# A change to a kernel

A Trainium2 kernel in Tile for eight cores. Each change is traced through the code before it is run; then its result is given, and at the end why.

## The inputs

From the reference program:

~~~python
D_MODEL = 2048
BATCH = 1
SEQ = 512
DEPTH = 2
N_META = 16
N_MIXERS = 2
EPS = 1e-6
A_INNER = 2 * D_MODEL
A_HEADS = 8
A_HEAD_IN = A_INNER // A_HEADS
A_DV = A_HEAD_IN
A_DQK = A_HEAD_IN // 2
A_CONV = 4
A_CHUNK = 64
B_HEAD_DIM = 128
B_HEADS = D_MODEL // B_HEAD_DIM
B_INNER = B_HEADS * B_HEAD_DIM
B_QBLOCK = 128
N_A = (DEPTH + 1) // 2
N_B = DEPTH // 2
kernel_name = 'hybrid_mlstm_fox_meta'
_drawn_inputs = setup_float32
def setup_float32(seed: int = 0) -> dict:
    key = jax.random.key(0)
    ks = jax.random.split(key, 24)
    nrm = jax.random.normal
    f32 = jnp.float32
    x = nrm(ks[0], (BATCH, SEQ, D_MODEL), f32)
    meta_tokens = nrm(ks[1], (N_META, D_MODEL), f32)
    a_norm = 1.0 + 0.02 * nrm(ks[2], (N_A, D_MODEL), f32)
    a_w_in = nrm(ks[3], (N_A, D_MODEL, 3 * A_INNER), f32) * D_MODEL ** -0.5
    a_conv_w = nrm(ks[4], (N_A, A_CONV, A_INNER), f32) * A_CONV ** -0.5
    a_conv_b = 0.02 * nrm(ks[5], (N_A, A_INNER), f32)
    a_w_q = nrm(ks[6], (N_A, A_HEADS, A_HEAD_IN, A_DQK), f32) * A_HEAD_IN ** -0.5
    a_w_k = nrm(ks[7], (N_A, A_HEADS, A_HEAD_IN, A_DQK), f32) * A_HEAD_IN ** -0.5
    a_w_v = nrm(ks[8], (N_A, A_HEADS, A_HEAD_IN, A_DV), f32) * A_HEAD_IN ** -0.5
    gate_in = 2 * A_HEADS * A_DQK + A_HEADS * A_DV
    a_w_gate = nrm(ks[9], (N_A, gate_in, 2 * A_HEADS), f32) * gate_in ** -0.5
    b_in = 0.1 * nrm(ks[10], (N_A, A_HEADS), f32)
    b_fg = jnp.linspace(3.0, 6.0, A_HEADS, dtype=f32)[None, :] + 0.1 * nrm(ks[11], (N_A, A_HEADS), f32)
    a_b_gate = jnp.concatenate([b_in, b_fg], axis=-1)
    a_head_norm = 1.0 + 0.02 * nrm(ks[12], (N_A, A_INNER), f32)
    a_skip = 1.0 + 0.02 * nrm(ks[13], (N_A, A_INNER), f32)
    a_w_out = nrm(ks[14], (N_A, A_INNER, D_MODEL), f32) * A_INNER ** -0.5
    b_norm = 1.0 + 0.02 * nrm(ks[15], (N_B, D_MODEL), f32)
    b_w_in = nrm(ks[16], (N_B, D_MODEL, 4 * B_INNER + B_HEADS), f32) * D_MODEL ** -0.5
    b_b_f = 3.0 + 0.5 * nrm(ks[17], (N_B, B_HEADS), f32)
    b_q_norm = 1.0 + 0.02 * nrm(ks[18], (N_B, B_HEAD_DIM), f32)
    b_k_norm = 1.0 + 0.02 * nrm(ks[19], (N_B, B_HEAD_DIM), f32)
    b_w_out = nrm(ks[20], (N_B, B_INNER, D_MODEL), f32) * B_INNER ** -0.5
    final_norm = 1.0 + 0.02 * nrm(ks[21], (D_MODEL,), f32)
    return {'x': x, 'meta_tokens': meta_tokens,
            'a_norm': a_norm, 'a_w_in': a_w_in, 'a_conv_w': a_conv_w, 'a_conv_b': a_conv_b,
            'a_w_q': a_w_q, 'a_w_k': a_w_k, 'a_w_v': a_w_v, 'a_w_gate': a_w_gate, 'a_b_gate': a_b_gate,
            'a_head_norm': a_head_norm, 'a_skip': a_skip, 'a_w_out': a_w_out,
            'b_norm': b_norm, 'b_w_in': b_w_in, 'b_b_f': b_b_f, 'b_q_norm': b_q_norm,
            'b_k_norm': b_k_norm, 'b_w_out': b_w_out, 'final_norm': final_norm}
def setup_float32(seed=0):
    import zlib
    import numpy as np
    out = dict(_drawn_inputs(seed))
    spreads = {}
    factors = {'a_conv_b': 3.274,
     'a_head_norm': 5.773,
     'a_skip': 8.0,
     'b_norm': 8.0,
     'b_q_norm': 8.0,
     'b_k_norm': 8.0,
     'final_norm': 2.764}
    for name, (base, spread) in spreads.items():
        noise = np.random.default_rng([zlib.crc32(name.encode()), seed]).standard_normal(out[name].shape)
        drawn = base * np.exp(spread * noise) if base else spread * noise
        out[name] = __import__('jax').numpy.asarray(drawn.astype(out[name].dtype))
    for name, factor in factors.items():
        out[name] = (out[name] * factor).astype(out[name].dtype)
    return out
def setup_inputs():
    return {k: jnp.asarray(v).astype(jnp.bfloat16) for k, v in setup_float32(0).items()}
~~~

## The kernel

This version passes the check below. Parts that the changes do not touch are left out, as marked.

~~~python
import math
from concourse import bass, mybir
F32 = mybir.dt.float32
BF = mybir.dt.bfloat16
FH = mybir.dt.float16
ACT = mybir.ActivationFunctionType
ALU = mybir.AluOpType
GROUPS = [list(range(8))]
CORES = ("core_a", "core_b", "hbm")
N_META = 16
EPS = 1e-6
BIG = 1e30
T0 = [0, 272]
NT = [272, 256]
SG = [[(0, 128), (128, 128), (256, 16)], [(0, 128), (128, 128)]]
# ... lines 16 to 32 left out
def kernel(tc, ins, outs):
# ... lines 34 to 46 left out
    ):
        V, S, G, PE, SP = nc.vector, nc.scalar, nc.gpsimd, nc.tensor, nc.sync
        def t272():
            return tp.tile([128, 272], F32, name="s272", bufs=4)
        def t2():
            return tp.tile([128, 2, 272], F32, name="t2", bufs=3)
        def mm_bank():
            return pmm.tile([128, 512], F32, name="mm")
        def sm_bank():
            return ptr.tile([128, 512], F32, name="tr")
# ... lines 57 to 59 left out
        SP.dma_start(out=xs[:, 1, :], in_=x[0, 112:240, cs])
        SP.dma_start(out=xs[16:128, 0, :], in_=x[0, 0:112, cs])
        cs_s = bass.ds(S.partition_id() * 256, 256)
        S.dma_start(out=xs[0:16, 0, :], in_=meta[:, cs_s])
        S.dma_start(out=xs[0:16, 2, :], in_=x[0, 240:256, cs_s])
        SP.dma_start(out=xs[:, 3:5, :], in_=x[0, 256:512, cs].rearrange("(g p) f -> p g f", p=128))
# ... lines 66 to 68 left out
        id_b = cp.tile([128, 128], BF, name="id_b")
# ... lines 70 to 72 left out
        cw = [smallf[:, 16 + 4 * j:20 + 4 * j] for j in range(4)]
        cb = smallf[:, 32:36]
        hn = smallf[:, 36:40]
# ... lines 76 to 96 left out
        def use_small2():
            V.tensor_copy(smallf[:, 36:50], small[:, 36:50])
            V.scalar_tensor_tensor(qkw[:], smallf[:, 46:47], float(128 ** -0.5), smallf[:, 47:48], op0=ALU.mult, op1=ALU.mult)
        def wtile(name, k, f, tag=None):
            return wp.tile([128, k, f], BF, name=name, tag=tag or name)
# ... lines 102 to 114 left out
        mask_ts = cp.tile([128, 128], F32, name="mask_ts")
# ... lines 116 to 131 left out
        wA = [wtile(f"wA{i}", 16, 512, tag=f"T{i}") for i in range(3)]
# ... lines 133 to 151 left out
        fng = wp.tile([128, 256], BF, name="fng")
        wBt = [None, None]
        def load_wB(which):
            wBt[which] = wtile(f"wB{which}", 16, 512, tag=("T0", "T3")[which])
            for i, off in enumerate(((0, 2048), (4096, 6160))[which]):
                SP.dma_start(out=wBt[which][:, :, 256 * i:256 * i + 256], in_=wbi[:, bass.ds(pid * 256 + off, 256)].rearrange("(k p) f -> p k f", p=128))
        def wBs(w, k, a0, n):
            return wBt[w // 2][:, k, 256 * (w % 2) + a0:256 * (w % 2) + a0 + n]
        def load_rest():
# ... lines 161 to 167 left out
            SP.dma_start(out=gwr[:, 2:4, :], in_=wg[bass.ds(pid * 256 + 2048, 256), :].rearrange("(k p) f -> p k f", p=128))
            SP.dma_start(out=gwr[:, 4:8, :], in_=wg[bass.ds(pid * 512 + 4096, 512), :].rearrange("(k p) f -> p k f", p=128))
            SP.dma_start(
                out=bgb[:],
                in_=ins["a_b_gate"][0, :].rearrange("(a s) -> s a", a=2)[bass.ds(pid, 1), :].rearrange("s a -> (s a)").partition_broadcast(128),
                allow_slow_non_contiguous=True,
            )
            for c in range(2):
                SP.dma_start(out=wo[:, 16 * c:16 * c + 16, :], in_=ins["a_w_out"][0, 2048 * c:2048 * c + 2048, :].rearrange("(k p) f -> p k f", p=128))
            SP.dma_start(out=wfr[:], in_=wbi[bass.ds(pid * 256, 256), 6144:6160].rearrange("(k p) f -> p k f", p=128))
            SP.dma_start(out=fng[:], in_=ins["final_norm"][:].partition_broadcast(128))
            load_wB(1)
        bg = cp.tile([128, 2], F32, name="bg")
        gw = wp.tile([128, 8, 16], FH, name="gw")
        gwv = wp.tile([128, 4, 16], BF, name="gwv")
        def prep_gate():
            V.tensor_copy(
                gw[:, 0:4, :].rearrange("p k (s a) -> p k s a", a=2),
                gwr[:, 0:4, :].rearrange("p k (a s) -> p k s a", a=2),
            )
            V.tensor_copy(
                gwv[:].rearrange("p k (s a) -> p k s a", a=2),
                gwr[:, 4:8, :].rearrange("p k (a s) -> p k s a", a=2),
# ... lines 191 to 203 stand in the diff
                    PE.matmul(ps[:, et * 16:et * 16 + 16], wvT[:, dt, et * 128:et * 128 + 128], gwv[:, dt, :], start=dt == 0, stop=dt == 3)
            V.tensor_copy(gw[:, 4:8, :].rearrange("p k f -> p (k f)"), ps[:, 0:64])
        def rsqrt_ip(dst, src, scale=1.0, bias=None):
            S.activation(dst, src, ACT.Ln, bias=bias if bias is not None else 0.0, scale=scale)
            S.activation(dst, dst, ACT.Exp, scale=-0.5)
        def sigmoid_from(dst, tmp, src_f32):
            S.activation(tmp, src_f32, ACT.Exp, scale=-1.0)
            S.activation(tmp, tmp, ACT.Ln, bias=onec[:])
            S.activation(dst, tmp, ACT.Exp, scale=-1.0)
        def logsig(dst, src, bias_ap, n):
            t = t272()
            S.activation(t[:, 0:n], src, ACT.Abs, bias=bias_ap)
            S.activation(t[:, 0:n], t[:, 0:n], ACT.Exp, scale=-1.0)
            S.activation(t[:, 0:n], t[:, 0:n], ACT.Ln, bias=onec[:])
            V.tensor_scalar(dst, src, bias_ap, 0.0, op0=ALU.add, op1=ALU.min)
            V.tensor_tensor(dst, dst, t[:, 0:n], op=ALU.subtract)
        def diag_cols(dst, src, n):
            for i in range(n):
                scr = tp.tile([128, 128], F32, name="dg", bufs=3)
                V.tensor_tensor_reduce(out=scr[:], in0=src[:, 128 * i:128 * i + 128], in1=id_f[:], scale=1.0, scalar=0.0,
                                       op0=ALU.mult, op1=ALU.add, accum_out=dst[:, i:i + 1])
        xT = [None, None]
        xm, qT, kT, vA, acol, xc = [None] * 2, [None] * 2, [None] * 2, [None] * 2, [None] * 2, [None] * 2
        Bc, Mc, em, yg, so, sz = [None] * 2, [None] * 2, [None] * 2, [None] * 2, [None] * 2, [None] * 2
# ... lines 228 to 232 left out
        def a_xT(h):
            N = NT[h]
            if h == 0:
                V.memset(stx[:], 1.0)
                for g in range(5):
                    r = xt_rows[g]
                    scr = tp.tile([128, 256], BF, name="b272", bufs=5)
# ... lines 240 to 243 left out
                ps = ptr.tile([128, 1024], BF, name="tr")
# ... lines 245 to 252 left out
            xT[h] = ap.tile([128, 16, N], FH, name="xT", tag=f"xT{h}")
            outs_ = [xT[h][:], stxg[:]] if h == 0 else [xT[h][:]]
            with tc.collective(replica_groups=GROUPS, shared_outs=outs_, sems=len(outs_)) as cc:
                if h == 0:
                    inc1 = cc.remote_dma_broadcast_einops(stxg[:], stx[:], remote_sem=cc.sems[1], repeat="R p f -> S p R f")
                inc = cc.remote_dma_broadcast_einops(xT[h][:], xo[:, :, 0:N], remote_sem=cc.sems[0], repeat="R p t f -> S p (R t) f")
                cc.wait_inc(cc.sems[0], inc, acquire=[xT[h][:]])
                if h == 0:
                    cc.wait_inc(cc.sems[1], inc1, acquire=[stxg[:]])
        def a_rstd():
# ... lines 263 to 265 left out
            for h in range(2):
                ps = sm_bank()
                o = 0
                for g in tg[h]:
                    r = xt_rows[g]
                    dg = tp.tile([128, 128], F32, name="dg", bufs=3)
                    V.tensor_scalar(dg[0:r, 0:r], id_f[0:r, 0:r], ssq[0:r, g:g + 1], None, op0=ALU.mult)
                    PE.matmul(ps[:, o:o + r], ones_f[0:r, 0:128], dg[0:r, 0:r], start=True, stop=True)
                    o += r
                S.copy(rs_bc[:, T0[h]:T0[h] + NT[h]], ps[:, 0:NT[h]])
        def rs(h):
            return rs_bc[:, T0[h]:T0[h] + NT[h]]
        def a_xm_init(h):
            N, P = NT[h], NP[h]
            xm[h] = ap.tile([128, 4, 3 + 384], FH, name=f"xm{h}")
            if h == 0:
                V.memset(xm[h][:, :, 0:3], 0.0)
                V.memset(xm[h][:, :, 3 + N:3 + P], 0.0)
            xc[h] = ap.tile([128, 4, 272], FH, name=f"xc{h}")
            kT[h] = ap.tile([128, 2, 384], FH, name=f"kT{h}")
            qT[h] = ap.tile([128, 2, 272], FH, name=f"qT{h}")
            if P > N:
                V.memset(kT[h][:, :, N:P], 0.0)
            vA[h] = ap.tile([128, len(SG[h]), 512], FH, name=f"vA{h}")
# ... lines 290 to 301 stand in the diff
            V.tensor_copy(xm[1][:, :, 0:3], xm[0][:, :, 272:275])
        def a_xm_f(h, f):
            N = NT[h]
            ps = mm_bank()
# ... lines 306 to 340 stand in the diff
                for d in range(2):
                    ps = mm_bank()
                    for e in range(4):
                        PE.matmul(ps[:, 0:N], w_[:, e, d * 128:d * 128 + 128], xc[h][:, e, 0:N], start=e == 0, stop=e == 3)
                    S.copy(dst[:, d, 0:N], ps[:, 0:N])
        gr = [None] * 2
        def a_gates_send(h):
            N = NT[h]
            ps = sm_bank()
            srcs = [(4 + e, xm[h][:, e, 3:3 + N]) for e in range(4)]
            srcs += [(0, qT[h][:, 0, 0:N]), (1, qT[h][:, 1, 0:N]), (2, kT[h][:, 0, 0:N]), (3, kT[h][:, 1, 0:N])]
            for i, (c, r) in enumerate(srcs):
                PE.matmul(ps[0:16, 0:N], gw[:, c, :], r, start=i == 0, stop=i == 7)
            gs = ap.tile([16, 272], F32, name="gs", tag="den")
            V.tensor_copy(gs[:, 0:N], ps[0:16, 0:N])
            gr[h] = ap.tile([16, 272], F32, name=f"gr{h}")
            with tc.collective(replica_groups=GROUPS, shared_outs=[gr[h][:, 0:N]], sems=1) as cc:
                inc = cc.remote_dma_broadcast_einops(gr[h][:, 0:N], gs[:, 0:N], remote_sem=cc.sems[0], rearrange="R (S a) f -> S (R a) f")
                cc.wait_inc(cc.sems[0], inc, acquire=[gr[h][:, 0:N]])
        def a_v1(h, i):
            ps = mm_bank()
            for e in range(4):
                PE.matmul(ps[:, :], xm[h][:, e, 3 + 128 * i:3 + 128 * i + 128], wv[:, e, :], start=e == 0, stop=e == 3)
            S.copy(vA[h][:, i, :], ps[:, :])
        def a_gates_recv(h):
            N, P = NT[h], NP[h]
            ig = ap.tile([128, 384], F32, name="ig")
            lf = t272()
            psf, psi = sm_bank(), sm_bank()
            PE.matmul(psf[:, 0:N], sel2[:, 1, :], gr[h][:, 0:N], start=True, stop=True)
            PE.matmul(psi[:, 0:N], sel2[:, 0, :], gr[h][:, 0:N], start=True, stop=True)
            logsig(lf[:, 0:N], psf[:, 0:N], bg[:, 1:2], N)
            Bc[h] = ap.tile([128, 272], F32, name=f"Bc{h}")
            Mc[h] = ap.tile([128, 272], F32, name=f"Mc{h}")
            V.tensor_tensor_scan(Bc[h][:, 0:N], ones_f[:, 0:N], lf[:, 0:N], 0.0 if h == 0 else Bc[0][:, 271:272], op0=ALU.mult, op1=ALU.add)
            if P > N:
                V.memset(ig[:, N:P], 0.0)
            V.scalar_tensor_tensor(ig[:, 0:N], psi[:, 0:N], bg[:, 0:1], Bc[h][:, 0:N], op0=ALU.add, op1=ALU.subtract)
            V.tensor_tensor_scan(Mc[h][:, 0:N], ig[:, 0:N], ig[:, 0:N], 0.0 if h == 0 else Mc[0][:, 271:272], op0=ALU.max, op1=ALU.max)
            acol[h] = ap.tile([128, 4], F32, name=f"acol{h}")
            diag_cols(acol[h], ig, len(SG[h]))
# ... lines 382 to 388 left out
        def a_scores(h, gi):
            N = NT[h]
            if gi == 0:
                wts[h] = ap.tile([128, 5, 272], FH, name="wt")
            hh, i, s0, tl, diag = mix_groups(h)[gi]
            ps = sm_bank()
            for d in range(2):
                PE.matmul(ps[:, tl:N], kT[hh][:, d, s0:s0 + 128], qT[h][:, d, tl:N], start=d == 0, stop=d == 1)
            D = t272()
            lo = tl
            if diag:
                wd = min(128, N - tl)
                mk = tp.tile([128, 128], F32, name="dg", bufs=3)
                V.tensor_tensor(mk[:, 0:wd], Mc[h][:, tl:tl + wd], mask_st[:, 0:wd], op=ALU.add)
                S.activation(D[:, tl:tl + wd], mk[:, 0:wd], ACT.Exp, bias=acol[hh][:, i:i + 1], scale=-1.0)
                lo = tl + wd
            if lo < N:
                S.activation(D[:, lo:N], Mc[h][:, lo:N], ACT.Exp, bias=acol[hh][:, i:i + 1], scale=-1.0)
            V.scalar_tensor_tensor(wts[h][:, gi, tl:N], ps[:, tl:N], 0.0625, D[:, tl:N], op0=ALU.mult, op1=ALU.mult)
        us, dens = [None] * 2, [None] * 2
        def a_num(h):
# ... lines 410 to 412 left out
            em_ = ap.tile([128, 272], F32, name="em")
# ... lines 414 to 417 left out
            us[h] = u
            sq = [tp.tile([128, 272], BF, name="b272", bufs=5) for _ in range(4)]
            for dt in range(4):
                ps = mm_bank()
                for gi, (hh, i, s0, tl, diag) in enumerate(glist):
                    PE.matmul(ps[:, tl:N], vA[hh][:, i, dt * 128:dt * 128 + 128], wt[:, gi, tl:N], start=gi == 0, stop=gi == len(glist) - 1, skip_group_check=True)
                V.tensor_tensor(u[:, dt, 0:N], ps[:, 0:N], so[h][:, dt, 0:N], op=ALU.mult)
                S.activation(sq[dt][:, 0:N], u[:, dt, 0:N], ACT.Square)
            psd = sm_bank()
            for gi, (hh, i, s0, tl, diag) in enumerate(glist):
                PE.matmul(psd[:, tl:N], ones_b[:], wt[:, gi, tl:N], start=gi == 0, stop=gi == len(glist) - 1, skip_group_check=True)
            den = ap.tile([128, 272], F32, name="den")
            S.activation(den[:, 0:N], psd[:, 0:N], ACT.Square, scale=float(EPS ** 0.5))
            V.tensor_tensor(den[:, 0:N], den[:, 0:N], em_[:, 0:N], op=ALU.max)
            dens[h] = (den, sq)
        def a_fin(h):
            N = NT[h]
            den, sq = dens[h]
            u = us[h]
            pss = sm_bank()
            for dt in range(4):
                PE.matmul(pss[:, 0:N], ones_b[:], sq[dt][:, 0:N], start=dt == 0, stop=dt == 3)
# ... lines 440 to 451 stand in the diff
                inc = cc.remote_dma_broadcast_einops(yg[h][:], y[:, :, 0:N], remote_sem=cc.sems[0], repeat="R p t f -> S p (R t) f")
                cc.wait_inc(cc.sems[0], inc, acquire=[yg[h][:]])
        hg, hTs, aux, hws, hss = [None] * 2, [None] * 2, [None] * 2, [None] * 2, [None] * 2
        def a_out(h, j):
            N = NT[h]
# ... lines 457 to 463 stand in the diff
            for g in tg[h]:
                r = xt_rows[g]
                PE.matmul(ps[:, o:o + r], xs[0:r, g, j * 128:j * 128 + 128], id_b[0:r, 0:r], start=o == 0, stop=False, skip_group_check=True)
                o += r
            for k in range(32):
                PE.matmul(ps[:, 0:N], wo[:, k, j * 128:j * 128 + 128], yg[h][:, k, :], start=False, stop=k == 31, skip_group_check=True)
            V.tensor_scalar(hw[:, j, :], ps[:, 0:N], g_b[:, j:j + 1], None, op0=ALU.mult)
            S.activation(hs[:, j, :], ps[:, 0:N], ACT.Square)
            S.copy(hT[:, j, :], ps[:, 0:N])
        def a_out_send(h):
            N = NT[h]
            hw, hs = hws[h], hss[h]
            ps = sm_bank()
            for j in range(2):
                PE.matmul(ps[0:24, 0:N], wf24[:, j].rearrange("p s a -> p (s a)"), hw[:, j, :], start=j == 0, stop=False)
            for j in range(2):
                PE.matmul(ps[0:24, 0:N], ss24[:].rearrange("p s a -> p (s a)"), hs[:, j, :], start=False, stop=j == 1)
            ax = ap.tile([24, N], F32, name="ax", tag="den")
            V.tensor_copy(ax[:], ps[0:24, 0:N])
            hg[h] = ap.tile([128, 16, N], FH, name=f"hg{h}", tag=f"xT{h}")
            aux[h] = ap.tile([24, N], F32, name=f"aux{h}", tag=f"gr{h}")
            with tc.collective(replica_groups=GROUPS, shared_outs=[hg[h][:], aux[h][:]], sems=2) as cc:
                i1 = cc.remote_dma_broadcast_einops(hg[h][:], hw[:], remote_sem=cc.sems[1], repeat="R p t f -> S p (R t) f")
                i0 = cc.remote_dma_broadcast_einops(aux[h][:], ax[:], remote_sem=cc.sems[0], rearrange="R (S a) f -> S (R a) f")
                cc.wait_inc(cc.sems[1], i1, acquire=[hg[h][:]])
                cc.wait_inc(cc.sems[0], i0, acquire=[aux[h][:]])
        kB, vB, qB, zB, r2c = [None] * 2, [None] * 2, [None] * 2, [None] * 2, [None] * 2
        msbs, r2s = [None] * 2, [None] * 2
        def b_aux(h):
# ... lines 493 to 506 left out
            qB[h] = ap.tile([128, 2, 256], FH, name=f"qB{h}", tag=f"qT{h}")
            kB[h] = ap.tile([128, 2, 272], FH, name=f"kB{h}", tag=f"kT{h}")
            vB[h] = ap.tile([128, len(SG[h]), 256], BF, name=f"vB{h}", tag=f"xm{h}")
            zB[h] = ap.tile([128, 2, 256], BF, name=f"zB{h}", tag=f"so{h}")
# ... lines 511 to 535 left out
        def b_qkn(h, which, st_):
            N = NT[h]
            q0 = N - 256
            o, n = (0, N) if which == 1 else (q0, 256)
            pss, sqs = st_
            r = t2()[:, :, 0:n]
            for a in range(2):
                ps2 = sm_bank()
                PE.matmul(ps2[:, 0:n], ones_b[:], sqs[a][:, 0:n], start=True, stop=True)
                V.scalar_tensor_tensor(r[:, a, :], ps2[:, 0:n], 1.0 / 128, msbs[h][:, o:o + n], op0=ALU.mult, op1=ALU.add)
            rsqrt_ip(r, r)
            for a in range(2):
                if which == 1:
                    V.scalar_tensor_tensor(kB[h][:, a, 0:n], pss[a][:, 0:n], qkw[:], r[:, a, :], op0=ALU.mult, op1=ALU.mult)
                else:
                    V.tensor_tensor(qB[h][:, a, :], pss[a][:, 0:n], r[:, a, :], op=ALU.mult)
        def b_v(h):
            for i, (s0, sn) in enumerate(SG[h]):
                ps = mm_bank()
                for k in range(16):
                    PE.matmul(ps[0:sn, 0:256], hg[h][:, k, s0:s0 + sn], wBs(2, k, 0, 256), start=k == 0, stop=k == 15)
                S.activation(vB[h][0:sn, i, :], ps[0:sn, 0:256], ACT.Copy, scale=r2c[h][0:sn, i:i + 1])
        def b_z(h):
            N = NT[h]
            q0 = N - 256
            pr = t2()[:, :, 0:256]
            for a in range(2):
                ps = mm_bank()
                for k in range(16):
                    PE.matmul(ps[:, 0:256], wBs(3, k, a * 128, 128), hg[h][:, k, q0:N], start=k == 0, stop=k == 15)
                V.tensor_tensor(pr[:, a, :], ps[:, 0:256], r2s[h][:, q0:N], op=ALU.mult)
            sg = t2()[:, :, 0:256]
# ... lines 568 to 639 stand in the diff
            ps = mm_bank()
            for j in range(2):
# ... lines 642 to 724 stand in the diff
            b_qkn(0, 1, st_)
            b_v(0)
# ... lines 727 to 769 stand in the diff
~~~

## The check

Each version is built for the chip and then run in the instruction-level simulator with its race detector on. The run must end, and the outputs must be finite and agree with the reference within bounds. A version can fail by a data race, a semaphore race, a deadlock, NaN or inf, wrong values, a read of memory that it has not written, or a refusal by the build. The simulator fills memory that was never written with NaN and refuses most reads of bytes that still belong to an earlier tile. Tile gives a tile its slot at its first write; tiles of one tag take their slots in the order in which the code first writes them, while other ready work may be reordered; a deadlock over slots is found when the kernel is built.

## Change 1, to the kernel above

~~~diff
--- before.py
+++ after.py
@@ -191,13 +191,17 @@
             )
             V.tensor_copy(bg[:], bgb[:])
             V.tensor_copy(wf24[:, :, :, 0:2], wfr[:].rearrange("p k (s a) -> p k s a", a=2))
-        def fold_gate_v():
+        wvTs = []
+        def fold_T():
             wvT = ap.tile([128, 4, 512], BF, name="wvT", tag="u")
             for dt in range(4):
                 ps = ptr.tile([128, 1024], BF, name="tr")
                 for et in range(4):
                     PE.transpose(ps[:, et * 128:et * 128 + 128], wv[:, et, dt * 128:dt * 128 + 128], id_b[:])
                 V.tensor_copy(wvT[:, dt, :], ps[:, 0:512])
+            wvTs.append(wvT)
+        def fold_mm():
+            wvT = wvTs[0]
             ps = sm_bank()
             for et in range(4):
                 for dt in range(4):
@@ -290,12 +294,10 @@
             so[h] = ap.tile([128, 4, 272], FH, name=f"so{h}")
             if h == 0:
                 sz[h] = ap.tile([128, 4, 272], FH, name=f"sz{h}", tag="sz")
-        def a_xm0_mm():
-            banks = [mm_bank() for _ in range(4)]
-            for k in range(16):
+        def a_xm0_mm(banks, k0, k1):
+            for k in range(k0, k1):
                 for f in range(4):
                     PE.matmul(banks[f][:, 0:272], wA[0][:, k, f * 128:f * 128 + 128], xT[0][:, k, 0:272], start=k == 0, stop=k == 15)
-            return banks
         def a_xm0_evac(banks):
             for f in range(4):
                 V.tensor_tensor(xm[0][:, f, 3:3 + 272], banks[f][:, 0:272], rs(0), op=ALU.mult)
@@ -306,35 +308,53 @@
             for k in range(16):
                 PE.matmul(ps[:, 0:N], wA[0][:, k, f * 128:f * 128 + 128], xT[h][:, k, 0:N], start=k == 0, stop=k == 15)
             V.tensor_tensor(xm[h][:, f, 3:3 + N], ps[:, 0:N], rs(h), op=ALU.mult)
-        def a_conv2(h, fp):
-            N = NT[h]
-            c = t2()[:, :, 0:N]
-            for i in range(2):
-                f = 2 * fp + i
-                V.tensor_scalar(c[:, i, :], xm[h][:, f, 3:3 + N], cw[3][:, f:f + 1], cb[:, f:f + 1], op0=ALU.mult, op1=ALU.add)
-                for j in (2, 1, 0):
-                    V.scalar_tensor_tensor(c[:, i, :], xm[h][:, f, j:j + N], cw[j][:, f:f + 1], c[:, i, :], op0=ALU.mult, op1=ALU.add)
-            sg = t2()[:, :, 0:N]
+        scr_tiles, scr_next = [None] * 2, [0, 0]
+        def scr2(h):
+            n = (8, 4)[h]
+            if scr_tiles[h] is None:
+                scr_tiles[h] = ap.tile([128, n, 2, 272], F32, name=f"scr{h}", tag=("yg", "xT0")[h])
+            i = scr_next[h] % n
+            scr_next[h] += 1
+            return scr_tiles[h][:, i, :, 0:NT[h]]
+        cbuf, ozbuf = {}, {}
+        def a_conv_c(h, f):
+            N = NT[h]
+            if f % 2 == 0:
+                cbuf[h, f // 2] = scr2(h)
+            c = cbuf[h, f // 2][:, f % 2, :]
+            V.tensor_scalar(c, xm[h][:, f, 3:3 + N], cw[3][:, f:f + 1], cb[:, f:f + 1], op0=ALU.mult, op1=ALU.add)
+            for j in (2, 1, 0):
+                V.scalar_tensor_tensor(c, xm[h][:, f, j:j + N], cw[j][:, f:f + 1], c, op0=ALU.mult, op1=ALU.add)
+        def a_conv_s(h, fp):
+            c = cbuf[h, fp]
+            sg = scr2(h)
+            cbuf[h, fp] = (c, sg)
             sigmoid_from(sg, sg, c)
-            V.tensor_tensor(xc[h][:, 2 * fp:2 * fp + 2, 0:N], sg, c, op=ALU.mult)
-        def a_oz2(h, which, fp):
-            N = NT[h]
-            pr = t2()[:, :, 0:N]
-            for i in range(2):
-                f = 2 * fp + i
-                ps = mm_bank()
-                for k in range(16):
-                    PE.matmul(ps[:, 0:N], wA[which][:, k, f * 128:f * 128 + 128], xT[h][:, k, 0:N], start=k == 0, stop=k == 15)
-                V.tensor_tensor(pr[:, i, :], ps[:, 0:N], rs(h), op=ALU.mult)
-            if h == 1 and which == 2 and fp == 0:
+        def a_conv_x(h, fp):
+            c, sg = cbuf[h, fp]
+            V.tensor_tensor(xc[h][:, 2 * fp:2 * fp + 2, 0:NT[h]], sg, c, op=ALU.mult)
+        def a_oz(h, which, f):
+            N = NT[h]
+            if f % 2 == 0:
+                ozbuf[h, which, f // 2] = t2()[:, :, 0:N] if h == 1 and which == 2 else scr2(h)
+            ps = mm_bank()
+            for k in range(16):
+                PE.matmul(ps[:, 0:N], wA[which][:, k, f * 128:f * 128 + 128], xT[h][:, k, 0:N], start=k == 0, stop=k == 15)
+            V.tensor_tensor(ozbuf[h, which, f // 2][:, f % 2, :], ps[:, 0:N], rs(h), op=ALU.mult)
+        def a_oz_s(h, which, fp):
+            N = NT[h]
+            pr = ozbuf[h, which, fp]
+            if which == 1:
+                sigmoid_from(so[h][:, 2 * fp:2 * fp + 2, 0:N], pr, pr)
+            else:
+                sg = t2()[:, :, 0:N] if h == 1 else scr2(h)
+                ozbuf[h, which, fp] = (pr, sg)
+                sigmoid_from(sg, sg, pr)
+        def a_oz_x(h, fp):
+            if h == 1 and fp == 0:
                 sz[1] = ap.tile([128, 4, 272], FH, name="sz1", tag="sz")
-            d = (so if which == 1 else sz)[h][:, 2 * fp:2 * fp + 2, 0:N]
-            if which == 1:
-                sigmoid_from(d, pr, pr)
-            else:
-                sg = t2()[:, :, 0:N]
-                sigmoid_from(sg, sg, pr)
-                V.tensor_tensor(d, sg, pr, op=ALU.mult)
+            pr, sg = ozbuf[h, 2, fp]
+            V.tensor_tensor(sz[h][:, 2 * fp:2 * fp + 2, 0:NT[h]], sg, pr, op=ALU.mult)
         def a_qk(h):
             N = NT[h]
             for w_, dst in ((wq, qT[h]), (wk, kT[h])):
@@ -440,12 +460,21 @@
             r = ap.tile([128, 272], F32, name="rn", tag="em")
             V.scalar_tensor_tensor(r[:, 0:N], pss[:, 0:N], 1.0 / 512, den[:, 0:N], op0=ALU.mult, op1=ALU.add)
             rsqrt_ip(r[:, 0:N], r[:, 0:N])
+            dens[h] = r
+        def a_fin_b(h):
+            N = NT[h]
+            r, u = dens[h], us[h]
             y = ap.tile([128, 4, 272], FH, name="y", tag="yA")
+            sxs = []
             for dt in range(4):
                 sx = tp.tile([128, 272], FH, name="b272", bufs=5)
                 V.tensor_scalar(sx[:, 0:N], xc[h][:, dt, 0:N], sk[:, dt:dt + 1], None, op0=ALU.mult)
+                sxs.append(sx)
+            for dt in range(4):
                 V.tensor_tensor(u[:, dt, 0:N], u[:, dt, 0:N], r[:, 0:N], op=ALU.mult)
-                V.scalar_tensor_tensor(u[:, dt, 0:N], u[:, dt, 0:N], hn[:, dt:dt + 1], sx[:, 0:N], op0=ALU.mult, op1=ALU.add)
+            for dt in range(4):
+                V.scalar_tensor_tensor(u[:, dt, 0:N], u[:, dt, 0:N], hn[:, dt:dt + 1], sxs[dt][:, 0:N], op0=ALU.mult, op1=ALU.add)
+            for dt in range(4):
                 V.tensor_tensor(y[:, dt, 0:N], u[:, dt, 0:N], sz[h][:, dt, 0:N], op=ALU.mult)
             yg[h] = ap.tile([128, 32, N], FH, name="yg", tag="yg")
             with tc.collective(replica_groups=GROUPS, shared_outs=[yg[h][:]], sems=1) as cc:
@@ -457,7 +486,7 @@
             if j == 0:
                 hTs[h] = ap.tile([128, 2, N], BF, name=f"hT{h}")
                 hws[h] = ap.tile([128, 2, N], FH, name="hw")
-                hss[h] = ap.tile([128, 2, N], BF, name="hs")
+                hss[h] = ap.tile([128, 2, N], BF, name="hs", tag="em")
             hT, hw, hs = hTs[h], hws[h], hss[h]
             ps = mm_bank()
             o = 0
@@ -568,72 +597,81 @@
             sigmoid_from(sg, sg, pr)
             V.tensor_tensor(zB[h][:, :, :], sg, pr, op=ALU.mult)
         yT, yq, yqh, Pms = {}, {}, {}, {}
-        def b_attn_s(b, a):
+        def b_scores(b):
             h, qi = b // 2, b % 2
             tb = N_META + 128 * b
             ns = tb + 128
-            lhs = qB[h][:, a, 128 * qi:128 * qi + 128]
-            ps = psc.tile([128, 512], F32, name="sc")
             two = ns > 512
-            pd = mm_bank()[:, 0:128] if two else ps[:, tb:ns]
-            mx = tp.tile([128, 8], F32, name="mx", bufs=4)
-            cd = tp.tile([128, 128], F32, name="dg", bufs=3)
-            V.tensor_tensor(cd[:], cfull[a][:, tb:ns], mask_ts[:], op=ALU.add)
-            segs = []
-            for lo, hi, dst, d0 in ((0, tb, ps, 0), (tb, ns, pd, tb)):
-                for hh in range(2):
-                    c0, c1 = max(lo, T0[hh]), min(hi, T0[hh] + NT[hh])
-                    if c0 < c1:
-                        segs.append((hh, c0, c1, dst, d0))
-            for hh, c0, c1, dst, d0 in segs:
-                PE.matmul(dst[:, c0 - d0:c1 - d0], lhs, kB[hh][:, a, c0 - T0[hh]:c1 - T0[hh]], start=True, stop=True, skip_group_check=True)
-            V.tensor_tensor_reduce(out=ps[:, 0:tb], in0=ps[:, 0:tb], in1=cfull[a][:, 0:tb], scale=1.0, scalar=-3e38,
-                                   op0=ALU.subtract, op1=ALU.max, accum_out=mx[:, 4:5])
-            V.tensor_tensor_reduce(out=pd, in0=pd, in1=cd[:], scale=1.0, scalar=mx[:, 4:5],
-                                   op0=ALU.subtract, op1=ALU.max, accum_out=mx[:, 0:1])
-            V.tensor_scalar(mx[:, 1:2], mx[:, 0:1], -1.0, None, op0=ALU.mult)
-            Pm = tp.tile([128, 528], BF, name="Pm", bufs=3)
-            if two:
-                S.activation(Pm[:, 0:tb], ps[:, 0:tb], ACT.Exp, bias=mx[:, 1:2], accum_out=mx[:, 5:6])
-                S.activation(Pm[:, tb:ns], pd, ACT.Exp, bias=mx[:, 1:2], accum_out=mx[:, 6:7])
-                V.tensor_tensor(mx[:, 2:3], mx[:, 5:6], mx[:, 6:7], op=ALU.add)
-            else:
-                S.activation(Pm[:, 0:ns], ps[:, 0:ns], ACT.Exp, bias=mx[:, 1:2], accum_out=mx[:, 2:3])
-            V.reciprocal(mx[:, 3:4], mx[:, 2:3])
-            V.tensor_scalar(Pm[:, 0:ns], Pm[:, 0:ns], mx[:, 3:4], None, op0=ALU.mult)
-            Pms[b, a] = Pm
-        def b_attn_v(b, a):
+            st_ = []
+            for a in range(2):
+                lhs = qB[h][:, a, 128 * qi:128 * qi + 128]
+                ps = psc.tile([128, 512], F32, name="sc")
+                pd = mm_bank()[:, 0:128] if two else ps[:, tb:ns]
+                mx = tp.tile([128, 8], F32, name="mx", bufs=4)
+                cd = tp.tile([128, 128], F32, name="dg", bufs=3)
+                V.tensor_tensor(cd[:], cfull[a][:, tb:ns], mask_ts[:], op=ALU.add)
+                for lo, hi, dst, d0 in ((0, tb, ps, 0), (tb, ns, pd, tb)):
+                    for hh in range(2):
+                        c0, c1 = max(lo, T0[hh]), min(hi, T0[hh] + NT[hh])
+                        if c0 < c1:
+                            PE.matmul(dst[:, c0 - d0:c1 - d0], lhs, kB[hh][:, a, c0 - T0[hh]:c1 - T0[hh]], start=True, stop=True, skip_group_check=True)
+                st_.append((ps, pd, mx, cd))
+            return st_
+        def b_soft(b, st_):
+            tb = N_META + 128 * b
+            ns = tb + 128
+            two = ns > 512
+            for a, (ps, pd, mx, cd) in enumerate(st_):
+                V.tensor_tensor_reduce(out=ps[:, 0:tb], in0=ps[:, 0:tb], in1=cfull[a][:, 0:tb], scale=1.0, scalar=-3e38,
+                                       op0=ALU.subtract, op1=ALU.max, accum_out=mx[:, 4:5])
+                V.tensor_tensor_reduce(out=pd, in0=pd, in1=cd[:], scale=1.0, scalar=mx[:, 4:5],
+                                       op0=ALU.subtract, op1=ALU.max, accum_out=mx[:, 0:1])
+                V.tensor_scalar(mx[:, 1:2], mx[:, 0:1], -1.0, None, op0=ALU.mult)
+                Pm = tp.tile([128, 528], BF, name="Pm", bufs=4)
+                if two:
+                    S.activation(Pm[:, 0:tb], ps[:, 0:tb], ACT.Exp, bias=mx[:, 1:2], accum_out=mx[:, 5:6])
+                    S.activation(Pm[:, tb:ns], pd, ACT.Exp, bias=mx[:, 1:2], accum_out=mx[:, 6:7])
+                else:
+                    S.activation(Pm[:, 0:ns], ps[:, 0:ns], ACT.Exp, bias=mx[:, 1:2], accum_out=mx[:, 2:3])
+                Pms[b, a] = Pm
+            for a, (ps, pd, mx, cd) in enumerate(st_):
+                if two:
+                    V.tensor_tensor(mx[:, 2:3], mx[:, 5:6], mx[:, 6:7], op=ALU.add)
+                V.reciprocal(mx[:, 3:4], mx[:, 2:3])
+                V.tensor_scalar(Pms[b, a][:, 0:ns], Pms[b, a][:, 0:ns], mx[:, 3:4], None, op0=ALU.mult)
+        def b_attn_v(b):
             h, qi = b // 2, b % 2
             ns = N_META + 128 * b + 128
-            Pm = Pms[b, a]
             grp = []
             for hh in range(h + 1):
                 for i, (s0, sn) in enumerate(SG[hh]):
                     g0 = T0[hh] + s0
                     if g0 < ns:
                         grp.append((hh, i, g0, min(sn, ns - g0)))
-            pt = ptr.tile([128, 1024], BF, name="tr")
-            pT = tp.tile([128, 5, 128], BF, name="pT")
-            for gi, (hh, i, g0, sn) in enumerate(grp):
-                PE.transpose(pt[0:sn, gi * 128:gi * 128 + 128], Pm[:, g0:g0 + sn], id_b[:])
-            for gi, (hh, i, g0, sn) in enumerate(grp):
-                (V.tensor_copy if gi % 2 == 0 else S.copy)(pT[0:sn, gi, :], pt[0:sn, gi * 128:gi * 128 + 128])
+            pTs = []
+            for a in range(2):
+                Pm = Pms[b, a]
+                pt = ptr.tile([128, 1024], BF, name="tr")
+                pT = tp.tile([128, 5, 128], BF, name="pT")
+                for gi, (hh, i, g0, sn) in enumerate(grp):
+                    PE.transpose(pt[0:sn, gi * 128:gi * 128 + 128], Pm[:, g0:g0 + sn], id_b[:])
+                for gi, (hh, i, g0, sn) in enumerate(grp):
+                    (V.tensor_copy if gi % 2 == 0 else S.copy)(pT[0:sn, gi, :], pt[0:sn, gi * 128:gi * 128 + 128])
+                pTs.append(pT)
+            yT[b] = ap.tile([128, 2, 128], FH, name=f"yT{b}")
             po = mm_bank()
-            for gi, (hh, i, g0, sn) in enumerate(grp):
-                PE.matmul(po[:, 0:128], vB[hh][0:sn, i, a * 128:a * 128 + 128], pT[0:sn, gi, :], start=gi == 0, stop=gi == len(grp) - 1)
-            if a == 0:
-                yT[b] = ap.tile([128, 2, 128], FH, name=f"yT{b}")
-            S.copy(yT[b][:, a, :], po[:, 0:128])
-        def b_send(b):
-            h, qi = b // 2, b % 2
-            V.tensor_tensor(yT[b][:], yT[b][:], zB[h][:, :, 128 * qi:128 * qi + 128], op=ALU.mult)
+            for a in range(2):
+                for gi, (hh, i, g0, sn) in enumerate(grp):
+                    PE.matmul(po[:, 128 * a:128 * a + 128], vB[hh][0:sn, i, a * 128:a * 128 + 128], pTs[a][0:sn, gi, :],
+                              start=gi == 0, stop=gi == len(grp) - 1, skip_group_check=True)
+            V.tensor_tensor(yT[b][:], po[:, 0:256].rearrange("p (a t) -> p a t", a=2), zB[h][:, :, 128 * qi:128 * qi + 128], op=ALU.mult)
+        def b_yq(b):
             if b % 2 == 0:
                 yqh[b // 2] = ap.tile([128, 2, 16, 128], FH, name=f"yq{b}", tag=f"xT{b // 2}")
             yq[b] = yqh[b // 2][:, b % 2]
-            with tc.collective(replica_groups=GROUPS, shared_outs=[yq[b]], sems=1) as cc:
-                inc = cc.remote_dma_broadcast_einops(yq[b], yT[b][:], remote_sem=cc.sems[0], repeat="R p t f -> S p (R t) f")
-                cc.wait_inc(cc.sems[0], inc, acquire=[yq[b]])
-        fps, stgs, ogs = {}, {}, []
+        def b_send(cc, sem, b):
+            return cc.remote_dma_broadcast_einops(yq[b], yT[b][:], remote_sem=sem, repeat="R p t f -> S p (R t) f")
+        sts, fos = {}, {}
         def b_out(b):
             h, qi = b // 2, b % 2
             q0 = NT[h] - 256 + 128 * qi
@@ -642,83 +680,121 @@
                 PE.matmul(ps[:, 128 * j:128 * j + 128], hTs[h][:, j, q0:q0 + 128], id_b[:], start=j == 0, stop=False, skip_group_check=True)
             for k in range(16):
                 PE.matmul(ps[:, 0:256], yq[b][:, k, :], wbo[:, k, :], start=False, stop=k == 15, skip_group_check=True)
-            st = tp.tile([128, 1], F32, name="st")
+            st = ap.tile([128, 1], F32, name=f"st{b}")
             scr = tp.tile([128, 256], BF, name="b272", bufs=5)
             S.activation(scr[:], ps[:, 0:256], ACT.Square, accum_out=st[:])
-            o_raw = ap.tile([128, 256], F32, name="o_raw", tag=f"Bc{b % 2}")
-            V.tensor_tensor(o_raw[:], ps[:, 0:256], fng[:], op=ALU.mult)
-            stg = ap.tile([128, 8, 1], F32, name=f"stg{b}")
-            with tc.collective(replica_groups=GROUPS, shared_outs=[stg[:]], sems=1) as cc:
-                inc = cc.remote_dma_broadcast_einops(stg[:], st[:], remote_sem=cc.sems[0], repeat="R p f -> S p R f")
-                cc.wait_inc(cc.sems[0], inc, acquire=[stg[:]])
-            fps[b], stgs[b] = o_raw, stg
+            fo = ap.tile([128, 256], FH, name=f"fo{b}", tag=f"yT{b}")
+            V.tensor_tensor(fo[:], ps[:, 0:256], fng[:], op=ALU.mult)
+            sts[b], fos[b] = st, fo
+        ogs, stgs = {}, {}
+        def b_og(b):
+            ogs[b] = og01[:, b] if b < 2 else og23[:, b - 2]
+            stgs[b] = ap.tile([128, 8, 1], F32, name=f"stg{b}")
+        def b_send_out(cc, sems, b):
+            i0 = cc.remote_dma_broadcast_einops(stgs[b][:], sts[b][:], remote_sem=sems[0], repeat="R p f -> S p R f")
+            i1 = cc.remote_dma_broadcast_einops(ogs[b], fos[b][:], remote_sem=sems[1], repeat="R p f -> S p R f")
+            return i0, i1
         def b_fin(b):
             rst = tp.tile([128, 1], F32, name="rst")
             V.tensor_reduce(rst[:], stgs[b][:].rearrange("p r q -> p q r"), axis=mybir.AxisListType.X, op=ALU.add)
             rsqrt_ip(rst[:], rst[:], scale=1.0 / 2048, bias=epsc[:])
-            fo = ap.tile([128, 256], BF, name=f"fo{b}", tag=f"yT{b}")
-            V.tensor_scalar(fo[:], fps[b][:], rst[:], None, op0=ALU.mult)
-            if b == 0:
-                ogs.append(ap.tile([128, 4, 8, 256], BF, name="og", tag="yg"))
-            og = ogs[0][:, b]
-            with tc.collective(replica_groups=GROUPS, shared_outs=[og], sems=1) as cc:
-                inc = cc.remote_dma_broadcast_einops(og, fo[:], remote_sem=cc.sems[0], repeat="R p f -> S p R f")
-                cc.wait_inc(cc.sems[0], inc, acquire=[og])
-            SP.dma_start(
-                out=out[0, 128 * b:128 * b + 128, :].rearrange("t (r c) -> t r c", r=8),
-                in_=og,
-            )
+            ob = obs[:, b]
+            V.tensor_scalar(ob[:, 0:5, :], ogs[b][:, 0:5, :], rst[:], None, op0=ALU.mult)
+            S.activation(ob[:, 5:8, :], ogs[b][:, 5:8, :], ACT.Copy, scale=rst[:])
+            SP.dma_start(out=out[0, 128 * b:128 * b + 128, 0:1280].rearrange("t (r c) -> t r c", r=5), in_=ob[:, 0:5, :])
+            S.dma_start(out=out[0, 128 * b:128 * b + 128, 1280:2048].rearrange("t (r c) -> t r c", r=3), in_=ob[:, 5:8, :])
         with tc.manual_schedule(engines={mybir.EngineType.PE, mybir.EngineType.DVE, mybir.EngineType.Activation, mybir.EngineType.Pool, mybir.EngineType.SP}):
             a_xT(0)
             load_rest()
             a_xT(1)
             a_xm_init(0)
             a_xm_init(1)
-            banks = a_xm0_mm()
+            banks = [mm_bank() for _ in range(4)]
+            a_xm0_mm(banks, 0, 8)
             a_rstd()
+            a_xm0_mm(banks, 8, 16)
             use_small()
             a_xm0_evac(banks)
-            a_conv2(0, 0)
-            a_oz2(0, 1, 0)
-            a_conv2(0, 1)
-            a_oz2(0, 1, 1)
-            a_oz2(0, 2, 0)
+            a_conv_c(0, 0)
+            a_conv_c(0, 1)
+            a_conv_s(0, 0)
+            a_oz(0, 1, 0)
+            a_oz(0, 1, 1)
+            a_oz_s(0, 1, 0)
+            a_conv_c(0, 2)
+            a_conv_c(0, 3)
+            a_conv_s(0, 1)
+            a_conv_x(0, 0)
+            a_oz(0, 1, 2)
+            a_oz(0, 1, 3)
+            a_conv_x(0, 1)
+            a_oz_s(0, 1, 1)
+            a_oz(0, 2, 0)
+            prep_gate()
+            fold_T()
+            a_oz(0, 2, 1)
+            fold_mm()
             a_qk(0)
-            prep_gate()
-            fold_gate_v()
-            a_oz2(0, 2, 1)
             a_gates_send(0)
-            for f in range(4):
-                a_xm_f(1, f)
+            a_oz_s(0, 2, 0)
+            a_oz(0, 2, 2)
+            a_oz_x(0, 0)
+            a_oz(0, 2, 3)
+            use_small2()
+            a_gates_recv(0)
+            a_oz_s(0, 2, 1)
             for i in range(3):
                 a_v1(0, i)
-            use_small2()
-            a_gates_recv(0)
-            load_wB(0)
-            a_oz2(1, 1, 0)
+            a_oz_x(0, 1)
+            a_xm_f(1, 0)
             for gi in range(3):
                 a_scores(0, gi)
-            a_oz2(1, 1, 1)
+            a_xm_f(1, 1)
+            a_xm_f(1, 2)
             a_num(0)
-            a_conv2(1, 0)
+            a_xm_f(1, 3)
+            load_wB(0)
             a_fin(0)
-            a_conv2(1, 1)
-            a_oz2(1, 2, 0)
+            a_fin_b(0)
+            a_oz(1, 1, 0)
+            a_conv_c(1, 0)
+            a_oz(1, 1, 1)
+            a_conv_c(1, 1)
+            a_conv_s(1, 0)
+            a_oz_s(1, 1, 0)
+            a_oz(1, 1, 2)
+            a_conv_c(1, 2)
+            a_conv_x(1, 0)
+            a_oz(1, 1, 3)
+            a_conv_c(1, 3)
+            a_conv_s(1, 1)
+            a_oz_s(1, 1, 1)
+            for i in range(2):
+                a_v1(1, i)
+            a_conv_x(1, 1)
             a_qk(1)
             a_gates_send(1)
-            for i in range(2):
-                a_v1(1, i)
             a_out(0, 0)
             a_gates_recv(1)
             a_out(0, 1)
             a_out_send(0)
             cfull = [wp.tile([128, 528], F32, name=f"cfull{a}", tag=("wq", "wk")[a]) for a in range(2)]
-            for gi in range(5):
+            a_oz(1, 2, 0)
+            for gi in range(3):
                 a_scores(1, gi)
-            a_oz2(1, 2, 1)
+            a_oz(1, 2, 1)
+            for gi in range(3, 5):
+                a_scores(1, gi)
+            a_oz_s(1, 2, 0)
+            a_oz(1, 2, 2)
             a_num(1)
+            a_oz_x(1, 0)
+            a_oz(1, 2, 3)
+            a_fin(1)
+            a_oz_s(1, 2, 1)
+            a_oz_x(1, 1)
+            a_fin_b(1)
             b_aux(0)
-            a_fin(1)
             st_ = b_qk(0, 1)
             b_c(0)
             st2 = b_qk(0, 0)
@@ -727,43 +803,67 @@
             b_qkn(0, 0, st2)
             wbo = wtile("wbo", 16, 256, tag="T1")
             SP.dma_start(out=wbo[:], in_=ins["b_w_out"][0].rearrange("(k p) f -> p k f", p=128))
-            for a in range(2):
-                b_attn_s(0, a)
+            st_ = b_scores(0)
             a_out(1, 0)
-            for a in range(2):
-                b_attn_v(0, a)
-            for a in range(2):
-                b_attn_s(1, a)
+            b_soft(0, st_)
+            st_ = b_scores(1)
             a_out(1, 1)
             a_out_send(1)
+            b_soft(1, st_)
             b_z(0)
-            for a in range(2):
-                b_attn_v(1, a)
-            b_send(0)
-            b_send(1)
+            b_attn_v(0)
+            b_attn_v(1)
+            b_yq(0)
+            b_yq(1)
+            with tc.collective(replica_groups=GROUPS, shared_outs=[yqh[0][:]], sems=2) as cc:
+                i0 = b_send(cc, cc.sems[0], 0)
+                i1 = b_send(cc, cc.sems[1], 1)
+                cc.wait_inc(cc.sems[0], i0, acquire=[yq[0]])
+                cc.wait_inc(cc.sems[1], i1, acquire=[yq[1]])
             b_aux(1)
             st_ = b_qk(1, 1)
             b_c(1)
             st2 = b_qk(1, 0)
             b_qkn(1, 1, st_)
+            b_z(1)
+            b_qkn(1, 0, st2)
+            st_ = b_scores(2)
             b_v(1)
-            b_qkn(1, 0, st2)
-            for a in range(2):
-                b_attn_s(2, a)
-            b_z(1)
-            for a in range(2):
-                b_attn_v(2, a)
-            b_send(2)
-            for a in range(2):
-                b_attn_s(3, a)
-            for a in range(2):
-                b_attn_v(3, a)
-            b_send(3)
-            for b in range(2):
-                b_out(b)
-            for b in range(2):
-                b_fin(b)
-            b_out(2)
-            b_out(3)
-            b_fin(2)
+            b_soft(2, st_)
+            og01 = ap.tile([128, 2, 8, 256], FH, name="og01", tag="yg")
+            b_og(0)
+            b_og(1)
+            b_out(0)
+            b_out(1)
+            with tc.collective(replica_groups=GROUPS, shared_outs=[og01[:], stgs[0][:], stgs[1][:]], sems=4) as cc:
+                for b in range(2):
+                    i0, i1 = b_send_out(cc, cc.sems[2 * b:2 * b + 2], b)
+                    cc.wait_inc(cc.sems[2 * b], i0, acquire=[stgs[b][:]])
+                    cc.wait_inc(cc.sems[2 * b + 1], i1, acquire=[ogs[b]])
+            b_attn_v(2)
+            st_ = b_scores(3)
+            b_soft(3, st_)
+            b_yq(2)
+            b_yq(3)
+            obs = wp.tile([128, 4, 8, 256], BF, name="obs", tag="T4")
+            og23 = wp.tile([128, 2, 8, 256], FH, name="og23", tag="T2")
+            b_og(2)
+            b_og(3)
+            with tc.collective(replica_groups=GROUPS, shared_outs=[yqh[1][:], ogs[2], stgs[2][:], ogs[3], stgs[3][:]], sems=6) as cc:
+                inc = b_send(cc, cc.sems[0], 2)
+                cc.wait_inc(cc.sems[0], inc, acquire=[yq[2]])
+                b_out(2)
+                b_attn_v(3)
+                inc = b_send(cc, cc.sems[1], 3)
+                cc.wait_inc(cc.sems[1], inc, acquire=[yq[3]])
+                i0, i1 = b_send_out(cc, cc.sems[2:4], 2)
+                cc.wait_inc(cc.sems[2], i0, acquire=[stgs[2][:]])
+                cc.wait_inc(cc.sems[3], i1, acquire=[ogs[2]])
+                for b in range(2):
+                    b_fin(b)
+                b_out(3)
+                b_fin(2)
+                i0, i1 = b_send_out(cc, cc.sems[4:6], 3)
+                cc.wait_inc(cc.sems[4], i0, acquire=[stgs[3][:]])
+                cc.wait_inc(cc.sems[5], i1, acquire=[ogs[3]])
             b_fin(3)
~~~

### Trace

1. Hunks, in order.
- `fold_gate_v` splits into `fold_T` (tag "u", "tr" banks) and `fold_mm`.
- `a_xm0_mm(banks, k0, k1)` is cut at k = 8; four "mm" banks.
- Conv and o/z functions are split. Scratch comes from `scr2`: an 8-slot tile on tag "yg" (h=0), a 4-slot tile on "xT0" (h=1).
- `a_fin` splits off `a_fin_b`, with four `sxs` live on "b272".
- `hs` moves to tag "em".
- Attention handles both heads per call; "Pm" gets 4 buffers; one `po` bank holds both heads.
- The output path sends fp16 `fo` and `st` together, scales after receipt, and adds `og01`, `og23`, `obs`, `st{b}`.
- The schedule is reordered; the last collective has 6 semaphores with compute inside.

2. Fold: does `gw` complete before its read? `prep_gate()` writes `gw[:, 0:4]` and `gwv`. `fold_T()` fills `wvT`, and `fold_mm()` reads both and writes `gw[:, 4:8]`. All three precede `a_gates_send(0)`. The next "u" tile is written in `a_num(0)`, after `fold_mm`. Order holds.

3. Split accumulation: `start=k == 0` fires once per bank, at k=0 in the first call; k=7 and k=8 carry neither flag; k=15 stops. `a_rstd` runs between and takes `sm_bank()`, tag "tr", in another pool. By the Trainium skill's PSUM page a `first_mm` clears only its own 2 KiB bank, so the four partial sums survive.

4. `scr2(0)` by hand. Size 8·2·272·4 = 17408 B; yg is 32·272·2 = 17408 B.
- Slot 0 is c(0), 1 is sg(0), 2 is o(0), 3 is c(1), 4 is sg(1), 5 is o(1), 6 is z(0), 7 is sg for z(0).
- Trip 9 (`a_oz(0, 2, 2)`) takes slot 0, whose last reader, `a_conv_x(0, 0)`, is earlier.
- Trip 10 (`a_oz_s(0, 2, 1)`) takes slot 1, read by the same call.

`yg[0]` comes in `a_fin_b(0)`, after `a_oz_x(0, 1)`, the last scratch read. Every slot is dead when reused.

5. `scr2(1)`: 4·2·272·4 = 8704 B against xT0's 16·272·2 = 8704 B. The earlier `xT[0]` was last read by `a_oz(0, 2, 3)`.
- Slots: o(0)=0, c(0)=1, sg(0)=2, o(1)=3.
- c(1) then takes 0, after `a_oz_s(1, 1, 0)` has read it.
- sg(1) takes 1, after `a_conv_x(1, 0)`.

`hg[0]` takes the tag in `a_out_send(0)`, after `a_conv_x(1, 1)` and `a_oz_s(1, 1, 1)`. Could a peer write early? `hg[h][:]` is a `shared_outs` entry of that collective, whose local slot must be granted.

6. z of the second half uses "t2" with 3 buffers: `a_oz(1,2,0)` takes the first, `a_oz_s(1,2,0)` the second, `a_oz(1,2,2)` the third. The fourth, in `a_oz_s(1,2,1)`, comes after `a_oz_x(1, 0)`, which last reads the first two. No cycle here. `sz[1]` is created in `a_oz_x(1, 0)`, after `a_fin_b(0)` read `sz[0]`.

7. "em" order: `em`(0), `rn`(0), `hs`(0), `em`(1), `rn`(1), `hs`(1). Even with one slot, does a reader follow its successor? `rn`(0) is read in `a_fin_b(0)`, before `a_out(0, 0)`. `hs`(0) is read in `a_out_send(0)`, before `a_num(1)`. `rn`(1) is read in `a_fin_b(1)`, before `a_out(1, 0)`. Both shapes take at most 1088 B. "b272": four `sq` are read in `a_fin` before the four `sx` need slots; 5 are available.

8. Moved inputs. `load_wB(0)` reuses T0 after `a_xm_f(1, 3)`, the last `wA[0]` read. `a_v1(0, i)` precedes `a_num(0)`. `a_conv_c(1, ·)` follows all four `a_xm_f(1, ·)`. `use_small2` precedes `a_fin_b(0)`, which reads `hn`. `zB`, `kB` and `vB` reuse `so`, `kT` and `xm` after `a_scores(1, ·)` and `a_v1`. None reads early.

9. Attention. `b_scores` writes two "sc" tiles before `b_soft`. The bank count of psc is in lines left out. "dg" holds 2 of 3, "mx" 2 of 4. `Pm`: blocks 0 and 1 make four tiles before `b_attn_v(0)`, and bufs=4. For b=3, ns = 528, so `pd` takes two "mm" banks, freed in `b_soft(3)` immediately after.
`pT` has two live tiles under an unseen default; with one slot the second copy waits on PE matmuls for a=0, which do not need it.

10. `po`: does the a=1 `start` destroy a=0? Its group has already stopped; the skill's PSUM page says only bits are cleared, not data, and columns 128:256 are disjoint. The product reads `po[:, 0:256]`, both halves written. VectorE takes one PSUM input, which is legal.

11. Projection order: `b_z(1)` runs while `st2` holds two "mm" banks. `a_xm0_mm` needs four at once, so two remain. `b_v(1)` precedes `b_attn_v(2)`.

12. Output path. `og01` (8192 B) takes "yg" after `a_out(1, 1)`. `og23` (8192 B) takes T2 after `a_oz(1, 2, 3)`. `obs` is 16384 B on T4, whose earlier holder is not printed. `fo` reuses `yT{b}` after that block's send was issued; the send's local read is an access that Tile tracks. fp16 range: final_norm near 2.8 on a residual of perhaps hundreds is well below 65504. `b_fin` casts to BF and scales by `rst`, the same product in another order; `ACT.Copy` with a pointer scale is legal, and DMAs from SP and ACT are plain copies.

13. Semaphores: og01 uses 2b and 2b+1 for b = 0, 1, hence 0..3 of 4. The last collective uses 0, 1, 2:4, 4:6, each for one send and one wait. `b_out(2)` follows the acquire of `yq[2]`, `b_out(3)` that of `yq[3]`; `b_fin(3)` follows the final acquires. Does any core wait for something a peer sends later than its own wait? All cores run one order, and each send precedes its wait. Readiness of `yqh[1]` needs `hg[1]` free: `b_qk(1)`, `b_z(1)` and `b_v(1)` are all earlier. Compute inside the collective block is new, and no printed line forbids it.

14. Space: "Pm" adds 1056 B, four `st{b}` add about 128 B padded, and `hs` gives back 1088 B a buffer plus the old `st`. Growth is tens of bytes at most; the total cannot be formed.

15. No fault was met. The riskiest new access is the remote write into `yqh[1]` and `og23` under one long collective, closed by listing them in `shared_outs` with a separate semaphore per send. The forecast is a pass, with residual doubt over unseen buffer counts and compute inside the collective.

Verdict before the run: it passes the check (chance of passing: 77 in 100).

### Result

The version passed the check.

## Why change 1 passed

A near version deadlocked:

~~~text
concourse.bass_interp.DeadlockException: Deadlock detected!
Tile hg0_1143 (needed by I-1145, InstRemoteDMABroadcastHostgenTriggerAnt from kernel.py::514) is waiting for a slot of tag 'xT0' of pool 'act' (bufs=1); all of that tag's slots are held by scr1_878.
Tile den_1293 (needed by I-1294, InstActivation from kernel.py::450) is waiting for a slot of tag 'den' (without tag= or offset=, a tile's tag is its name) of pool 'act' (bufs=1); all of that tag's slots are held by ax_1141.
If the tiles on a line above must be live at the same time, raise bufs= for their tag or give some of them another tag.
[cut]
~~~

From that version to this one:

~~~diff
--- before.py
+++ after.py
@@ -337,5 +337,5 @@
             N = NT[h]
             if f % 2 == 0:
-                ozbuf[h, which, f // 2] = scr2(h)
+                ozbuf[h, which, f // 2] = t2()[:, :, 0:N] if h == 1 and which == 2 else scr2(h)
             ps = mm_bank()
             for k in range(16):
@@ -348,5 +348,5 @@
                 sigmoid_from(so[h][:, 2 * fp:2 * fp + 2, 0:N], pr, pr)
             else:
-                sg = scr2(h)
+                sg = t2()[:, :, 0:N] if h == 1 else scr2(h)
                 ozbuf[h, which, fp] = (pr, sg)
                 sigmoid_from(sg, sg, pr)
~~~

The place that could most easily break is tag `xT0`. The message gives this tag one slot (`bufs=1`), and four tiles pass through it in turn: `xT[0]`, `scr1`, `hg[0]`, which `a_out_send(0)` needs, and later `yqh[0]`. So `hg[0]` waits for every use of `scr1`, also for one that stands after `a_out_send(0)` in the schedule.

In the near version the `which == 2` calls for h=1 also took `scr2`. `a_oz(1, 2, 0)` and `a_oz_s(1, 2, 0)` stand after `a_out_send(0)`, so `scr1` still had later users and could not be released. The message says this: `hg0_1143` waits for `xT0`, "held by scr1_878".

The `den` line closes the circle: the last `scr1` uses in the near version, such as `a_oz_x(1, 0)`, stand behind `a_num(1)`. `ax_1141` is read by the second send of that same collective, behind the stuck instruction from kernel.py::514, and `den_1293` in `a_num(1)` needs its slot.

The passing lines, `t2()[:, :, 0:N] if h == 1 and which == 2 else scr2(h)` and `t2()[:, :, 0:N] if h == 1 else scr2(h)`, move these late tiles to "t2". The last `scr1` reader is then `a_conv_x(1, 1)`, before the send.

The rule, from the message: a later tile of a full tag waits until the holder is released. Tile found this while building, so nothing reached a chip.

The trace in hindsight. Step 5 decided it: `scr1`'s last uses, `a_conv_x(1, 1)` and `a_oz_s(1, 1, 1)`, precede `hg[0]`. Step 6 covers the replacement buffers.

The count in step 6 is right: `a_oz(1, 2, 0)`, `a_oz_s(1, 2, 0)`, `a_oz(1, 2, 2)` and `a_oz_s(1, 2, 1)` take four "t2" tiles in that order, and the fourth comes after `a_oz_x(1, 0)` has read the first two. No step of the trace is shown false by the run.

Step 9 (psc and `pT` counts), step 12 (T4's holder) and step 14 (space) rested on left-out lines. The pass settles them for the build, along with compute inside the collective.

To carry over. When scratch borrows a single-slot tag between two long-lived tiles, list every scratch use in schedule order and check that the last one stands before the instruction that first writes the tag's next tile.
